# Reordering the last down-projection pass, its final RMS norm across ScalarE and VectorE, and a split store of the last row tile

A Trainium2 kernel in raw Bass, reviewed for correctness before it was run.

## The reference

~~~python
import math
import jax, jax.numpy as jnp
from jax import lax
import numpy as np
D_MODEL = 1024
BATCH = 1
SEQ = 1024
DEPTH = 1
DEC_BATCH = 8
DEC_SEQ = 8
PAST_LEN = 512
PAGE_SIZE = 128
DIFF_HEADS = 8
DIFF_HEAD_DIM = 64
DIFF_V_DIM = 2 * DIFF_HEAD_DIM
ROT_DIM = DIFF_HEAD_DIM // 4
ROPE_THETA = 500000.0
Q_BLOCK = 128
RET_HEADS = 4
RET_KEY_DIM = 256
RET_VALUE_DIM = 512
RET_THETA = 10000.0
RET_CHUNK = 128
FFN_HIDDEN = ((8 * D_MODEL // 3 + 255) // 256) * 256
NORM_EPS = 1e-5
NEG_INF = -1e30
DIFF_QK_W = DIFF_HEADS * 2 * DIFF_HEAD_DIM
DIFF_V_W = DIFF_HEADS * DIFF_V_DIM
RET_QK_W = RET_HEADS * RET_KEY_DIM
RET_V_W = RET_HEADS * RET_VALUE_DIM
IN_WIDTHS = (DIFF_QK_W, DIFF_QK_W, DIFF_V_W, RET_QK_W, RET_QK_W, RET_V_W, RET_V_W, D_MODEL, D_MODEL)
IN_W = sum(IN_WIDTHS)
kernel_name = "hybrid_diffattn_retention_decode_step"
F32 = jnp.float32
def rms_norm(x, g):
    xf = x.astype(F32)
    y = xf * lax.rsqrt(jnp.mean(xf * xf, axis=-1, keepdims=True) + NORM_EPS)
    return (y * g.astype(F32)).astype(x.dtype)
def rms_plain(xf):
    return xf * lax.rsqrt(jnp.mean(xf * xf, axis=-1, keepdims=True) + NORM_EPS)
def partial_rope(x, pos):
    half = ROT_DIM // 2
    freqs = jnp.exp(-math.log(ROPE_THETA) * jnp.arange(half, dtype=F32) * (2.0 / ROT_DIM))
    ang = pos[:, None] * freqs[None, :]
    cos = jnp.cos(ang)[None, :, None, None, :]
    sin = jnp.sin(ang)[None, :, None, None, :]
    xf = x.astype(F32)
    x1 = xf[..., :half]
    x2 = xf[..., half:ROT_DIM]
    out = jnp.concatenate([x1 * cos - x2 * sin, x2 * cos + x1 * sin, xf[..., ROT_DIM:]], axis=-1)
    return out.astype(x.dtype)
def ret_rotate(x, pos):
    half = RET_KEY_DIM // 2
    angle = jnp.exp(-math.log(RET_THETA) * jnp.linspace(0.0, 1.0, half, dtype=F32))
    ang = pos[:, None] * angle[None, :]
    cos = jnp.cos(ang)[None, :, None, :]
    sin = jnp.sin(ang)[None, :, None, :]
    xf = x.astype(F32).reshape(x.shape[:-1] + (half, 2))
    xe, xo = xf[..., 0], xf[..., 1]
    out = jnp.stack([xe * cos - xo * sin, xo * cos + xe * sin], axis=-1).reshape(x.shape)
    return out.astype(x.dtype)
def project_in(xn, w_in, pos):
    B, T = xn.shape[:2]
    splits = [int(s) for s in np.cumsum(IN_WIDTHS)[:-1]]
    qa, ka, va, qr, kr, vr, gr, gate_a, gate_b = jnp.split(xn @ w_in, splits, axis=-1)
    qa = partial_rope(qa.reshape(B, T, DIFF_HEADS, 2, DIFF_HEAD_DIM), pos)
    ka = partial_rope(ka.reshape(B, T, DIFF_HEADS, 2, DIFF_HEAD_DIM), pos)
    va = va.reshape(B, T, DIFF_HEADS, DIFF_V_DIM)
    qr = ret_rotate(qr.reshape(B, T, RET_HEADS, RET_KEY_DIM), pos)
    kr = ret_rotate(kr.reshape(B, T, RET_HEADS, RET_KEY_DIM), pos) * (RET_KEY_DIM ** -0.5)
    vr = vr.reshape(B, T, RET_HEADS, RET_VALUE_DIM)
    return qa, ka, va, qr, kr, vr, gr, gate_a, gate_b
def diff_scores(q, k, v, mask, lam):
    s = jnp.einsum('bqhcd,bkhcd->bhcqk', q, k).astype(F32) * (DIFF_HEAD_DIM ** -0.5)
    s = jnp.where(mask[None, None, None], s, NEG_INF)
    p = jax.nn.softmax(s, axis=-1)
    w = p[:, :, 0] - lam * p[:, :, 1]
    return jnp.einsum('bhqk,bkhe->bqhe', w.astype(v.dtype), v)
def diff_attn_prompt(q, k, v, lam):
    B, T = q.shape[:2]
    nb = T // Q_BLOCK
    qb = q.reshape(B, nb, Q_BLOCK, DIFF_HEADS, 2, DIFF_HEAD_DIM).swapaxes(0, 1)
    kpos = jnp.arange(T)
    def one_block(args):
        qi, bi = args
        qpos = bi * Q_BLOCK + jnp.arange(Q_BLOCK)
        return diff_scores(qi, k, v, qpos[:, None] >= kpos[None, :], lam)
    ob = lax.map(one_block, (qb, jnp.arange(nb)))
    return ob.swapaxes(0, 1).reshape(B, T, DIFF_HEADS, DIFF_V_DIM)
def diff_attn_sample(q, k_new, v_new, k_cache, v_cache, page_table, lam):
    DB, T = q.shape[:2]
    k_past = k_cache[page_table].reshape(DB, -1, DIFF_HEADS, 2, DIFF_HEAD_DIM)
    v_past = v_cache[page_table].reshape(DB, -1, DIFF_HEADS, DIFF_V_DIM)
    P = k_past.shape[1]
    k_all = jnp.concatenate([k_past, k_new], axis=1)
    v_all = jnp.concatenate([v_past, v_new], axis=1)
    mask = jnp.concatenate([jnp.ones((T, P), bool), jnp.tril(jnp.ones((T, T), bool))], axis=1)
    return diff_scores(q, k_all, v_all, mask, lam)
def ret_chunk(S, q, k, v, log_gamma):
    C = q.shape[1]
    idx = jnp.arange(C, dtype=F32)
    rel = idx[:, None] - idx[None, :]
    decay = jnp.where(rel >= 0, jnp.exp(log_gamma[:, None, None] * jnp.maximum(rel, 0.0)), 0.0)
    qk = jnp.einsum('bihd,bjhd->bhij', q, k) * decay[None]
    o = jnp.einsum('bhij,bjhe->bihe', qk, v)
    q_dec = jnp.exp((idx[:, None] + 1.0) * log_gamma[None, :])
    o = o + jnp.einsum('bihd,bhde->bihe', q * q_dec[None, :, :, None], S)
    k_dec = jnp.exp((C - 1.0 - idx)[:, None] * log_gamma[None, :])
    S_new = jnp.exp(C * log_gamma)[None, :, None, None] * S + jnp.einsum('bjhd,bjhe->bhde', k * k_dec[None, :, :, None], v)
    return S_new, o
def retention_prompt(q, k, v, log_gamma):
    B, T = q.shape[:2]
    nc = T // RET_CHUNK
    def chunks(x):
        return x.astype(F32).reshape((B, nc, RET_CHUNK) + x.shape[2:]).swapaxes(0, 1)
    S0 = jnp.zeros((B, RET_HEADS, RET_KEY_DIM, RET_VALUE_DIM), F32)
    S, o = lax.scan(lambda S, c: ret_chunk(S, c[0], c[1], c[2], log_gamma), S0, (chunks(q), chunks(k), chunks(v)))
    return S, o.swapaxes(0, 1).reshape(B, T, RET_HEADS, RET_VALUE_DIM)
def merge_out(oa, orr, gr, gate_a, gate_b, b_gate, subln_g, lam_init, w_pa, w_pb, w_o):
    B, T = oa.shape[:2]
    dtype = gr.dtype
    a = (rms_plain(oa.astype(F32)) * subln_g.astype(F32) * (1.0 - lam_init)).reshape(B, T, DIFF_V_W).astype(dtype)
    r = rms_plain(orr.astype(F32)).reshape(B, T, RET_V_W).astype(dtype) * jax.nn.silu(gr)
    ba, bb = jnp.split(b_gate, 2)
    m = jax.nn.sigmoid(gate_a + ba) * (a @ w_pa) + jax.nn.sigmoid(gate_b + bb) * (r @ w_pb)
    return m @ w_o
def swiglu(x, w_gu, w_down):
    g, u = jnp.split(x @ w_gu, 2, axis=-1)
    return (jax.nn.silu(g) * u) @ w_down
def setup_inputs(seed: int = 0) -> dict:
    key = jax.random.key(seed)
    ks = jax.random.split(key, 24)
    n_pages = PAST_LEN // PAGE_SIZE
    n_used = DEC_BATCH * n_pages
    n_phys = n_used + n_used // 4
    page_table = jax.random.permutation(ks[0], n_phys)[:n_used].reshape(DEC_BATCH, n_pages).astype(jnp.int32)
    def nrm(k, shape, scale):
        return scale * jax.random.normal(k, shape, F32)
    return {
        "x_prompt": nrm(ks[1], (BATCH, SEQ, D_MODEL), 1.0),
        "x_sample": nrm(ks[2], (DEC_BATCH, DEC_SEQ, D_MODEL), 1.0),
        "cache_k": nrm(ks[3], (DEPTH, n_phys, PAGE_SIZE, DIFF_HEADS, 2, DIFF_HEAD_DIM), 1.0),
        "cache_v": nrm(ks[4], (DEPTH, n_phys, PAGE_SIZE, DIFF_HEADS, DIFF_V_DIM), 1.0),
        "state_ret": nrm(ks[5], (DEPTH, DEC_BATCH, RET_HEADS, RET_KEY_DIM, RET_VALUE_DIM), 0.5),
        "page_table": page_table,
        "norm_mix_g": 1.0 + nrm(ks[6], (DEPTH, D_MODEL), 0.02),
        "w_in": nrm(ks[7], (DEPTH, D_MODEL, IN_W), D_MODEL ** -0.5),
        "b_gate": nrm(ks[8], (DEPTH, 2 * D_MODEL), 0.02),
        "lambda_q1": nrm(ks[9], (DEPTH, DIFF_HEAD_DIM), 0.1),
        "lambda_k1": nrm(ks[10], (DEPTH, DIFF_HEAD_DIM), 0.1),
        "lambda_q2": nrm(ks[11], (DEPTH, DIFF_HEAD_DIM), 0.1),
        "lambda_k2": nrm(ks[12], (DEPTH, DIFF_HEAD_DIM), 0.1),
        "subln_g": 1.0 + nrm(ks[13], (DEPTH, DIFF_V_DIM), 0.02),
        "w_pa": nrm(ks[14], (DEPTH, DIFF_V_W, D_MODEL), DIFF_V_W ** -0.5),
        "w_pb": nrm(ks[15], (DEPTH, RET_V_W, D_MODEL), RET_V_W ** -0.5),
        "w_o": nrm(ks[16], (DEPTH, D_MODEL, D_MODEL), D_MODEL ** -0.5),
        "norm_ffn_g": 1.0 + nrm(ks[17], (DEPTH, D_MODEL), 0.02),
        "w_gu": nrm(ks[18], (DEPTH, D_MODEL, 2 * FFN_HIDDEN), D_MODEL ** -0.5),
        "w_down": nrm(ks[19], (DEPTH, FFN_HIDDEN, D_MODEL), FFN_HIDDEN ** -0.5),
        "norm_final_g": 1.0 + nrm(ks[20], (D_MODEL,), 0.02),
    }
def reference(x_prompt, x_sample, cache_k, cache_v, state_ret, page_table,
              norm_mix_g, w_in, b_gate, lambda_q1, lambda_k1, lambda_q2, lambda_k2,
              subln_g, w_pa, w_pb, w_o, norm_ffn_g, w_gu, w_down, norm_final_g):
    T_p = x_prompt.shape[1]
    T_s = x_sample.shape[1]
    past = page_table.shape[1] * cache_k.shape[2]
    pos_p = jnp.arange(T_p, dtype=F32)
    pos_s = jnp.arange(T_s, dtype=F32) + past
    log_gamma = jnp.log(1.0 - jnp.exp2(-5.0 - jnp.arange(RET_HEADS, dtype=F32)))
    hp, hs = x_prompt, x_sample
    kp_l, vp_l, sp_l, ks_l, vs_l, ss_l = [], [], [], [], [], []
    for l in range(DEPTH):
        lam_init = 0.8 - 0.6 * math.exp(-0.3 * l)
        lam = (jnp.exp(jnp.sum(lambda_q1[l].astype(F32) * lambda_k1[l].astype(F32)))
               - jnp.exp(jnp.sum(lambda_q2[l].astype(F32) * lambda_k2[l].astype(F32))) + lam_init)
        xn = rms_norm(hp, norm_mix_g[l])
        qa, ka, va, qr, kr, vr, gr, g_a, g_b = project_in(xn, w_in[l], pos_p)
        oa = diff_attn_prompt(qa, ka, va, lam)
        s_p, orr = retention_prompt(qr, kr, vr, log_gamma)
        hp = hp + merge_out(oa, orr, gr, g_a, g_b, b_gate[l], subln_g[l], lam_init, w_pa[l], w_pb[l], w_o[l])
        hp = hp + swiglu(rms_norm(hp, norm_ffn_g[l]), w_gu[l], w_down[l])
        kp_l.append(ka)
        vp_l.append(va)
        sp_l.append(s_p.astype(x_prompt.dtype))
        xn = rms_norm(hs, norm_mix_g[l])
        qa, ka, va, qr, kr, vr, gr, g_a, g_b = project_in(xn, w_in[l], pos_s)
        oa = diff_attn_sample(qa, ka, va, cache_k[l], cache_v[l], page_table, lam)
        s_s, orr = ret_chunk(state_ret[l].astype(F32), qr.astype(F32), kr.astype(F32), vr.astype(F32), log_gamma)
        hs = hs + merge_out(oa, orr, gr, g_a, g_b, b_gate[l], subln_g[l], lam_init, w_pa[l], w_pb[l], w_o[l])
        hs = hs + swiglu(rms_norm(hs, norm_ffn_g[l]), w_gu[l], w_down[l])
        ks_l.append(ka)
        vs_l.append(va)
        ss_l.append(s_s.astype(state_ret.dtype))
    y_prompt = rms_norm(hp, norm_final_g)
    y_sample = rms_norm(hs, norm_final_g)
    return (y_prompt, y_sample, jnp.stack(kp_l), jnp.stack(vp_l), jnp.stack(sp_l),
            jnp.stack(ks_l), jnp.stack(vs_l), jnp.stack(ss_l))
_drawn_inputs = setup_inputs
def setup_inputs(seed=0):
    import zlib
    import numpy as np
    out = dict(_drawn_inputs(seed))
    spreads = {}
    factors = {'b_gate': 8.0,
     'lambda_q1': 8.0,
     'lambda_k1': 8.0,
     'subln_g': 6.538,
     'norm_ffn_g': 4.284,
     'norm_final_g': 2.957}
    for name, (base, spread) in spreads.items():
        noise = np.random.default_rng([zlib.crc32(name.encode()), seed]).standard_normal(out[name].shape)
        drawn = base * np.exp(spread * noise) if base else spread * noise
        out[name] = __import__('jax').numpy.asarray(drawn.astype(out[name].dtype))
    for name, factor in factors.items():
        out[name] = (out[name] * factor).astype(out[name].dtype)
    return out
~~~

## The kernel before

This version passed the check below.

Parts that the change does not touch are left out, as marked.

~~~python
import math
from contextlib import ExitStack
import numpy as np
import concourse.bass as bass
from concourse import mybir
F = mybir.dt.float32
R = mybir.dt.float32r
I32 = mybir.dt.int32
BF = mybir.dt.bfloat16
ALU = mybir.AluOpType
ACT = mybir.ActivationFunctionType
AX = mybir.AxisListType
D = 1024
TP = 1024
DB, DS = 8, 8
TS = DB * DS
T = TP + TS
NT = TP // 128 + 1
SAMPLE = NT - 1
KD = D // 128
PAST, PAGE = 512, 128
NPG = PAST // PAGE
N_PHYS = 40
DH, DHD, DV = 8, 64, 128
RH, RK, RV = 4, 256, 512
CH = 128
NC = TP // CH
FFN = 2816
NEG = -1e30
EPS = 1e-5
LAM_INIT = 0.8 - 0.6 * math.exp(-0.3 * 0)
WN = 512
N_TM = 14
N_FM = 8
N_GU = FFN // 256
DOWN_K = [8, 8, 6]
CHUNKS = [(0, 384), (384, 384), (768, 320)]
RING = 6
QA, KA, VA, QR, KR, VR = 0, 1024, 2048, 3072, 4096, 5120
PW = N_TM * WN
G_R, G_A, G_B = 0, 2048, 3072
W_TM, W_FM = 0, N_TM
W_PA = W_FM + N_FM
W_PB = W_PA + 2
W_O = W_PB + 4
W_GU = W_O + 2
W_DN = W_GU + N_GU
N_W = W_DN + 2 * len(DOWN_K)
W_NK = [KD] * W_DN + [k for k in DOWN_K for _ in range(2)]
PAIRS = FFN // 128
HT, HC = T // 2, T // 4
SLOTS = KD
FRONT = 3
OPERANDS = {True: ("A11", "A12", "A21", "A22"), False: ("A11", "S2", "A12", "S3", "S1", "A22", "S4")}
V_STEPS = {True: ("g", "h"), False: ("u2", "c11", "g", "u3", "c22", "u4", "c21", "h1", "c12", "g2", "h")}
S_STEPS = {True: ("sig",), False: ("p1", "sig", "sig2")}
V_LAST = ("g0", "h0", "g1", "h1", "g", "h")
S_LAST = ("sig0", "sig1", "sig")
def v_names(n):
    return V_LAST if n == PAIRS - 1 else V_STEPS[plain(n)]
def s_names(n):
    return S_LAST if n == PAIRS - 1 else S_STEPS[plain(n)]
def pair_bank(n, block, c):
    if n == PAIRS - 1:
        return 4 + 2 * c + block if c < 2 else block
    return RING + c if n == 0 and block == 0 and c < 2 else 3 * block + c
def plain(n):
    return n < FRONT or n == PAIRS - 1
def operand(n, name=None):
    return sum(len(OPERANDS[plain(m)]) for m in range(n)) + (OPERANDS[plain(n)].index(name) if name else 0)
def v_step(n, name):
    return len(BY_DVE) + sum(len(v_names(m)) for m in range(n)) + v_names(n).index(name) + 1
def s_step(n, name):
    return sum(len(s_names(m)) for m in range(n)) + s_names(n).index(name) + 1
N_OPERANDS = operand(PAIRS)
DN_PART = [(0, 2), (2, 3), (3, NT)]
LAST_ORDER = [*range(NT - 2), SAMPLE, NT - 2]
def dn_place(w, t):
    return banks_before(w) + (LAST_ORDER.index(t) if w == N_W - 1 else t)
BY_DVE = [5, 6, 7]
PIECES = 2 * KD - len(BY_DVE) - 4
def split_count(w, h):
    if w == 0:
        return 4 * (h + 1) - (len(BY_DVE) if h else 0)
    return KD - len(BY_DVE) + 4 * (h + 1) if w == 1 else PIECES + 2 * w + h + 1
def tile_no(w):
    return w - N_GU if w >= W_DN else w
def rows(t):
    return TS if t == SAMPLE else 128
def banks_before(w):
    n = 0
    for v in range(w):
        if v == W_GU:
            n += 2 * NT
        n += 0 if W_GU <= v < W_DN else NT if v < W_FM or W_O <= v < W_GU or v >= W_DN else 12
    return n + (2 * NT if w == W_GU else 0)
class Count:
    def __init__(self, sem):
        self.sem, self.n, self.i, self.per = sem, 0, None, 0
    def loop(self, i, per):
        self.i, self.per, self.at = i, per, self.n
    def end(self, rounds):
        assert self.n - self.at == self.per, (self.n - self.at, self.per)
        self.n = self.at + self.per * rounds
        self.i = None
    def value(self):
        return self.n if self.i is None else self.i * self.per + self.n
# ... lines 108 to 112 left out
def hybrid_layer(nc, x_prompt, x_sample, cache_k, cache_v, state_ret, page_table, norm_mix_g, w_in, b_gate,
                 lambda_q1, lambda_k1, lambda_q2, lambda_k2, subln_g, w_pa, w_pb, w_o, norm_ffn_g, w_gu,
                 w_down, norm_final_g, c_ident, c_rope_diff, c_rope_ret, c_causal, c_comb,
                 c_ret, c_ret_new, c_ret_qdec,
                 y_prompt, y_sample, k_prompt, v_prompt, ret_prompt, k_sample, v_sample, ret_sample):
    ctx = ExitStack()
    sb = lambda name, shape, dt=F, st=ctx: st.enter_context(nc.sbuf_tensor(name, shape, dt))
    sem = lambda name: ctx.enter_context(nc.semaphore(name))
    proj = nc.dram_tensor("proj", [T, PW], F).ap()
    gates = nc.dram_tensor("gates", [4 * D, T], F).ap()
    a_t = nc.dram_tensor("a_t", [D, T], F).ap()
    r_t = nc.dram_tensor("r_t", [2 * D, T], F).ap()
    h_t = nc.dram_tensor("h_t", [FFN, T], F).ap()
    ident = sb("ident", [128, 128])
    gain = sb("gain", [128, T])
    rope_diff = sb("rope_diff", [128, NT, 2, 16])
    stage = [sb(f"stage{h}", [128, KD // 2, WN]) for h in range(2)]
# ... lines 130 to 133 left out
    ss = sb("ss", [128, NT])
    rstd = sb("rstd", [128, NT])
    newton = sb("newton", [128, NT])
    ones = sb("ones", [128, 1])
# ... lines 138 to 161 left out
    x_rows = acc1[:, :].rearrange("p (t d) -> p t d", d=D)
    h_rows = acc2[:, :].rearrange("p (t d) -> p t d", d=D)
    m_t = acc2[:, 0:KD * T].rearrange("p (k n) -> p k n", n=T)
    psum = ctx.enter_context(nc.psum_tensor("psum", [128, 8, 512], F))
# ... lines 166 to 236 left out
    def gpsimd_program(pool):
# ... lines 238 to 295 left out
        for w in range(W_DN, N_W):
            first = {W_DN: operand(PAIRS - 1), W_DN + 1: N_OPERANDS}
            split(w, w % 2, W_NK[w], used=None if w in first else banks_before(w - 1), done=first.get(w),
                  no=tile_no(w), loaded=32 * W_GU + 64 * N_GU + 32 * (w - W_DN))
    def norm_no(tag, t):
        return LAST_ORDER.index(t) if tag == "final" else t
    def act_square(act, tag, src, t):
        p, squares = rows(t), norm_sems[tag]["squares"]
        if norm_no(tag, t):
            act.wait_ge(squares, norm_no(tag, t))
        nc.scalar.activation(edge[0:p, 2176:3200], src[0:p, t, :], ACT.Square,
                             accum_out=ss[0:p, t:t + 1]).then_inc(squares, 1)
    def act_deviation(act, tag, t):
        p, s = rows(t), norm_sems[tag]
        act.wait_ge(s["variance"], norm_no(tag, t) + 1)
        nc.scalar.activation(rstd[0:p, t:t + 1], ss[0:p, t:t + 1], ACT.Sqrt).then_inc(s["deviation"], 1)
    def dve_rstd(dve, tag, t):
        p, s = rows(t), norm_sems[tag]
        v, y, z = ss[0:p, t:t + 1], rstd[0:p, t:t + 1], newton[0:p, t:t + 1]
        dve.wait_ge(s["squares"], norm_no(tag, t) + 1)
        nc.vector.tensor_scalar(v, v, 1.0 / D, EPS, ALU.mult, ALU.add).then_inc(s["variance"], 1)
        dve.wait_ge(s["deviation"], norm_no(tag, t) + 1)
        dstep.done(nc.vector.reciprocal(y, y))
        dstep.wait(dve)
# ... lines 320 to 329 left out
    def dve_scale_tile(dve, tag, src, t, place=None):
# ... lines 331 to 333 left out
        nc.vector.scalar_tensor_tensor(scaled_rows(tag, t), src[0:p, t, :], rstd[0:p, t:t + 1], gain[0:p, 0:D], ALU.mult,
                                       ALU.mult).then_inc(s["scaled"], 1)
    def pe_norm_tile(pe, tag, t, place):
        p, (full, free, bank) = rows(t), norm_banks[tag]
        pe.wait_ge(norm_sems[tag]["scaled"], t + 1)
        for b in range(2):
            g = place(b)
# ... lines 341 to 347 left out
    def act_high_tile(act, tag, t, place, xh, xs, bs=range(2)):
        for b in bs:
# ... lines 350 to 353 left out
            nc.scalar.copy(xh[:, 4 * b:4 * b + 4, t * 128:t * 128 + rows(t)],
                           transposed(tag, g, t)).then_inc(norm_sems[tag]["high"], 1)
    def dve_low_tile(dve, tag, t, place, xh, xl, xs):
        for b in range(2):
            g = place(b)
            dve.wait_ge(norm_sems[tag]["high"], 2 * t + b + 1)
            ks = slice(4 * b, 4 * b + 4)
            high = xh[:, ks, t * 128:t * 128 + rows(t)].bitcast(F)
# ... lines 362 to 365 left out
    def pe_token_tile(pe, xh, xl, xs, s, split, g, nk=KD, ready=None, ahead=None, behind=None, steps=None, pieces=False,
                      inside=None):
        for t, ks in steps or [(t, range(nk)) for t in range(NT)]:
            count, bank = g(t)
            if ks[0] == 0:
                if ahead is not None:
                    ahead(t)
                pe.wait_ge(bank_free, count + 1)
            for k in ks:
                if inside is not None and (t, k) in inside:
# ... lines 376 to 395 left out
    def pe_feature_tile(pe, xh, xl, s, split, g, order=range(4), free=None, ready=None, beside=None):
        for j, m in enumerate(order):
            for c in range(3):
                count, bank = g(3 * j + c)
                if c == 0:
                    pe.wait_ge(bank_free, count + 3)
            for k in range(KD):
                if beside is not None:
# ... lines 404 to 417 left out
    def sp_load_gain(sp, g):
        sp.dma_start(gain[:, 0:D], g.partition_broadcast(128)).then_inc(gain_loaded, 16)
    X_GROUPS = [1, 1, NT - 2]
    def x_group(t):
        return min(t, 2)
    def token_rows(x, xs, t):
        return x[0, t * 128:(t + 1) * 128, :] if t < SAMPLE else xs.rearrange("b t d -> (b t) d")
    def sp_project(sp):
        def load_x(t):
            sp.dma_start(x_rows[0:rows(t), t, :], token_rows(x_prompt, x_sample, t)).then_inc(x_loaded[x_group(t)], 16)
        load_x(0)
        sp_load_gain(sp, norm_mix_g[0])
# ... lines 430 to 471 left out
        for s in range(3):
            sp.wait_ge(stored[s], 16 * (1 + N_TM * NT // 3))
        sp_gates(sp)
    VR_I = 5
    G_TM = 0
# ... lines 477 to 493 left out
    def act_project(act):
# ... lines 495 to 522 left out
        with act.Fori(0, W_KR // 2) as i:
            for u in range(2 * NT):
# ... lines 525 to 527 left out
                slot = edge[0:rows(t), u % 3 * WN:(u % 3 + 1) * WN]
                nc.scalar.copy(slot, psum[0:rows(t), g % RING, :]).then_inc(raw_ready, 1)
                if t == SAMPLE:
                    act.wait_ge(raw_ready, i * (2 * NT) + (u + 1))
                    nc.scalar.copy(edge[0:TS, 2560:3072], psum[TS:2 * TS, g % RING, :]).then_inc(half_ready, 1)
                    act.wait_ge(half_ready, i * 2 + (u // NT + 1))
                else:
# ... lines 535 to 541 left out
    def dve_project(dve):
# ... lines 543 to 590 left out
        def copies(first, n):
            with dve.Fori(first, first + n) as i:
                for j in range(2):
                    combine(i, NT * j + SAMPLE, i * 2 + (j + 1)).then_inc(roped, 1)
        rotations(0, 2, rotate_diff, 0)
        copies(2, 1)
# ... lines 597 to 602 left out
    NQ = TP // 128
    STEPS = DH * NQ
    HALF = TP // 2
    VR_UNITS = 4 * NT
    G_VR = 2 * NT * VR_I
    SB_, TB, XB, VB = 0, 4, 5, 6
# ... lines 609 to 649 left out
    X_AT = {}
# ... lines 651 to 657 left out
    X_LAST = ("O", 2 * DH - 1)
    X_ORDER = [("K", 0), ("Q", 0)] + [X_AT[n] for n in range(STEPS) if n in X_AT] + [X_LAST]
    X_LOADS = [x for x in X_ORDER if x[0] != "O"]
# ... lines 661 to 664 left out
    AHEAD, TAIL = 12, 6
    N_GROUPS = VR_UNITS * KD
# ... lines 667 to 678 left out
    UNITS_OF = {n: [u for u in range(VR_UNITS) if unit_beat(u) == n] for n in range(-1, STEPS + 1)}
# ... lines 680 to 697 left out
    def sp_vr_attention(sp):
# ... lines 699 to 710 left out
        def copy_rows(n):
# ... lines 712 to 716 left out
            out = dst_new if t == SAMPLE else dst[t * 128:(t + 1) * 128, :]
            sp.dma_start(out, proj[t * 128:t * 128 + rows(t), col:col + D]).then_inc(copied, 16)
        for m in range(2, 4):
            sp_load_qk(sp, m)
# ... lines 721 to 999 left out
    W_KR, W_VR = 6, 10
    G_KR = NT * W_KR
    DEC_AHEAD, DEC_BEAT = 8, 35
    assert DEC_AHEAD + DEC_BEAT * DB == VR_UNITS * KD
    ST, SN, PT_, BM, BQ = 0, 1, 2, 4, 5
    PAGES_OUT = NPG + 1
# ... lines 1006 to 1055 left out
    def pe_token_groups(pe, w0):
        for u in range(VR_UNITS):
            w, t, g = w0 + u // NT, u % NT, NT * w0 + u
            if u >= 2 or w0 != W_KR:
                pe.wait_ge(bank_free, RING + g - 1)
            for k in range(KD):
                if t == 0 and k % 4 == 0:
# ... lines 1063 to 1156 left out
    def pe_kr_decode(pe):
# ... lines 1158 to 1217 left out
        project(4)
        pe.wait_ge(bank_free, RING + G_KR)
        pe.wait_ge(new_loaded, 48)
        for b, x in enumerate((k_new, q_new)):
# ... lines 1222 to 1362 left out
    KT = RK // 128
    VT = RV // 128
    CHB = RH * NC
    BT, BO, BU, BR, BG, BN, BA = 0, 1, 2, 3, 4, 6, 7
    ROWS = 4 * N_FM
    LAG, BEAT = 4 * 24, 21
    G_FM = banks_before(W_FM)
# ... lines 1370 to 1455 left out
    QUAD_BANKS = (BO, BR, BN, BA)
    QUAD_AT = {}
# ... lines 1458 to 1461 left out
    STORE_AT = {at + 8 + 2 * j: (n // 2, j) for at, n in QUAD_AT.items() if n % 2 for j in range(4)}
    RELOAD_AT = {at + 9: (g + 1, j) for at, (g, j) in STORE_AT.items()}
    HIGH_AT = [3, 6, 15, 16, 18, 20, 22]
    LOW_AT = [5, 8, 17, 18, 20, 22, 23]
    LOAD_AT = {11: 3, 13: 4, 20: 5, 22: 6, 23: 7}
# ... lines 1467 to 1621 left out
    def pe_gates(pe):
# ... lines 1623 to 1675 left out
        def last_row():
            row = ROWS - 1
            w, m, s = W_FM + row // 4, row % 4, row // 4 % 2
            for k in range(KD):
                for c, (a, width) in enumerate(CHUNKS):
# ... lines 1681 to 1683 left out
                    elif k == 0:
                        pe.wait_ge(bank_free, RING + G_FM + gate_holder(q) + 1)
                    sample_piece(row, 3 * k + c)
                    for n, (wt, x) in enumerate(((w_h, xt_h1), (w_h, xt_l1), (w_l, xt_h1))):
# ... lines 1688 to 1694 left out
        def gate_groups():
            for q in range(3 * ROWS - 3):
# ... lines 1697 to 1702 left out
                else:
                    pe.wait_ge(bank_free, RING + G_FM + q - 1)
                for k in range(KD):
                    sample_piece(row, 8 * c + k)
# ... lines 1707 to 1789 left out
    def act_gates(act):
# ... lines 1791 to 1808 left out
        def unit(q):
# ... lines 1810 to 1823 left out
            else:
# ... lines 1825 to 1829 left out
                nc.scalar.activation(edge[:, row % 2 * T + a:row % 2 * T + a + width], psum[:, gate_bank(q), 0:width],
                                     ACT.Sigmoid, bias=bias[:, row - 16:row - 15]).then_inc(bank_free, 1)
                if c == 2:
                    act.wait_ge(bank_free, RING + G_FM + q + 1)
                    act.sem_inc(gate_ready, 1)
        def gate_steps():
# ... lines 1836 to 2018 left out
    h_keep = nc.dram_tensor("h_keep", [T, D], F).ap()
# ... lines 2020 to 2027 left out
    READ_BY = {"A11": "c11", "S2": "u2", "A12": "c11", "S3": "u3", "S1": "u4", "A22": "c21", "S4": "c12"}
# ... lines 2029 to 2066 left out
    T_SUM_AT = {(0, "g"): 0, (0, "h"): 1, (1, "g"): 2, (1, "h"): 3}
    T_LOW_AT = {(0, "h"): 0, (1, "g"): 1, (1, "h"): 2, (2, "g"): 3}
# ... lines 2069 to 2077 left out
    SG = 2 * T
    G_M, G_O, G_O1 = banks_before(W_PA), banks_before(W_O), banks_before(W_O) + NT
    G_GU, G_DN = banks_before(W_GU), banks_before(W_DN)
    N_MERGE = 3
    UNITS = D // 128
# ... lines 2083 to 2129 left out
    def sp_finish(sp):
# ... lines 2131 to 2151 left out
        for t in range(NT):
            sp.dma_start(h_rows[0:rows(t), t, :], token_rows(x_prompt, x_sample, t)).then_inc(x_loaded[x_group(t)], 16)
        load_pair(sp, 0)
        load_pair(sp, 1)
        for t in range(NT):
            sp.wait_ge(norm_sems["ffn"]["scaled"], t + 1)
            sp.dma_start(h_keep[t * 128:t * 128 + rows(t), :], h_rows[0:rows(t), t, :]).then_inc(copied, 16)
        for s in range(2):
            sp.sem_inc(h_stored[s], 16)
# ... lines 2161 to 2163 left out
        for n in range(PAIRS):
# ... lines 2165 to 2168 left out
            if n == PAIRS - 2:
                load_w(sp, W_DN)
        def load_rows(t):
            sp.dma_start(h_rows[0:rows(t), t, :], h_keep[t * 128:t * 128 + rows(t), :]).then_inc(x_loaded[x_group(t)], 16)
        def load_h(c, t):
            n, nk, k0 = c * NT + t, DOWN_K[c], sum(DOWN_K[:c])
# ... lines 2175 to 2178 left out
                             "(k p) n -> p k n", p=128)).then_inc(xin_loaded[n % 2], 16)
        sp.wait_ge(op_split, operand(PAIRS - 1))
        sp.wait_ge(h_stored[0], 16 * (1 + KD // 2))
        sp.wait_ge(h_stored[1], 16 * (1 + KD // 2))
        load_h(0, 0)
        sp.wait_ge(op_done, operand(PAIRS - 1))
        sp.wait_ge(copied, 16 * 3 * NT)
        for t in range(2):
            load_rows(t)
        for s in range(2):
            sp.wait_ge(h_stored[s], 16 * (PAIRS // 2 + (s == 0)))
        for t in range(1, SAMPLE):
            load_h(0, t)
            load_rows(t + 1)
        store_h(PAIRS - 1)
        load_w(sp, W_DN + 1)
        sp.wait_ge(h_stored[1], 16 * (PAIRS // 2 + 1))
        load_h(0, SAMPLE)
        sp.wait_ge(xt_ready, (N_MERGE + 1) * KD + NT)
        sp_load_gain(sp, norm_final_g)
        load_w(sp, W_DN + 2)
        for c in range(1, len(DOWN_K)):
            for t in range(NT):
                load_h(c, t)
                if t == 3:
                    load_w(sp, W_DN + 2 * c + 1)
            if c + 1 < len(DOWN_K):
                load_w(sp, W_DN + 2 * c + 2)
        for t in LAST_ORDER:
            sp.wait_ge(norm_sems["final"]["scaled"], norm_no("final", t) + 1)
            sp.dma_start(token_rows(y_prompt, y_sample, t), h_rows[0:rows(t), t, :]).then_inc(copied, 16)
        for s in range(2):
            sp.wait_ge(a_stored[s], 16 * DH)
        sp.wait_ge(copied, 16 * 4 * NT)
    def pe_finish(pe):
        with pe.Fori(0, N_MERGE) as i:
            for j in range(2):
                pe_feature_tile(pe, xt_h2, xt_l2, j, i * 4 + split_count(W_PA + j, 0),
                                lambda c: (i * 24 + (G_M + 12 * j + c), (G_M + 12 * j + c) % RING),
                                free=xt_free if j else None,
                                ready=None if j else lambda k: (xt_ready, i * KD + (k + 1)))
        pe_token_tile(pe, xt_h2, xt_l2, xs_hl2, 0, split_count(W_O, 0), lambda t: (G_O + t, (G_O + t) % RING),
                      steps=[(t, range(KD - 1)) for t in range(2)] + [(t, [KD - 1]) for t in range(2)]
                      + [(t, range(KD)) for t in range(2, NT)],
                      ready=lambda t, k: (xt_ready, N_MERGE * KD + k + 1) if t == 0 else None)
        def behind(t):
            if t >= 2:
                pe_norm_tile(pe, "ffn", t - 2, lambda b: o1_place("N", t - 2, b))
        pe_token_tile(pe, xt_h2, xt_l2, xs_hl2, 1, split_count(W_O + 1, 0), lambda t: (o1_place("O", t), o1_place("O", t) % RING),
                      behind=behind)
        def plain_pair(n):
            for block, names in enumerate((("A11", "A12"), ("A21", "A22"))):
                if n == 0 and block == 0:
                    first_gate()
                    continue
                if n:
                    pe.wait_ge(v_done, v_step(n - 1, "g" if block == 0 and plain(n - 1) else "h" if plain(n - 1) else "c12"))
                for k in range(KD):
                    o = operand(n, names[k // 4])
                    if k % 4 == 0:
                        pe.wait_ge(op_split, o + 1)
                    for i, (w, x) in enumerate(((op_h, xt_h2), (op_h, xt_l2), (op_l, xt_h2))):
                        for c, (a, width) in enumerate(CHUNKS):
                            last = nc.tensor.matmul(psum[:, pair_bank(n, block, c), 0:width], w(o)[:, k % 4, :], x[:, k, a:a + width],
                                                    start=k == 0 and i == 0, stop=k == KD - 1 and i == 2)
                    if k % 4 == 3:
                        last.then_inc(op_done, 1)
        def product(n, name, x):
# ... lines 2247 to 2253 left out
            for c in range(2):
                at = slice(HC * c, HC * (c + 1))
                for k in range(4):
                    for i, (w, low) in enumerate(((op_h, False), (op_h, True), (op_l, False))):
                        last = nc.tensor.matmul(psum[:, 2 * (no % 4) + c, 0:HC], w(o)[:, k, :], x_piece(x, k, low)[:, at],
                                                start=k == 0 and i == 0, stop=k == 3 and i == 2)
# ... lines 2260 to 2270 left out
        def piece(n, block, c, ks):
            a, width = CHUNKS[c]
            for k in ks:
                o = operand(n, (("A11", "A12"), ("A21", "A22"))[block][k // 4])
                if c == 0 and k % 4 == 0:
                    pe.wait_ge(op_split, o + 1)
                for i, (w, x) in enumerate(((op_h, xt_h2), (op_h, xt_l2), (op_l, xt_h2))):
                    last = nc.tensor.matmul(psum[:, pair_bank(n, block, c), 0:width], w(o)[:, k % 4, :], x[:, k, a:a + width],
                                            start=k == 0 and i == 0, stop=k == KD - 1 and i == 2)
            return last
        def first_gate():
            pe.wait_ge(bank_free, RING + o1_place("N", 2, 1) + 1)
            piece(0, 0, 0, range(KD))
            behind(NT)
            pe.wait_ge(bank_free, RING + o1_place("N", 5, 1) + 1)
            piece(0, 0, 1, range(4))
            behind(NT + 1)
            piece(0, 0, 1, range(4, KD))
            pe.wait_ge(bank_free, RING + G_GU)
            for h in range(2):
                piece(0, 0, 2, range(4 * h, 4 * h + 4)).then_inc(op_done, 1)
        def last_pair(n):
            for c, read in enumerate(("u3", "u4", "c21")):
                pe.wait_ge(v_done, v_step(n - 1, read))
                for block in range(2):
# ... lines 2296 to 2309 left out
        for w in range(W_DN, N_W):
            c, n = divmod(w - W_DN, 2)
            pe_token_tile(pe, xt_h2, xt_l2, xs_hl2, w % 2, split_count(tile_no(w), 0), lambda t: (dn_place(w, t), dn_place(w, t) % RING), DOWN_K[c],
                          steps=[(t, range(DOWN_K[c])) for t in LAST_ORDER] if w == N_W - 1 else None,
                          ahead=last_pair_read if w == W_DN else None,
                          ready=lambda t, k: (xt_ready, (N_MERGE + 1) * KD + c * NT + t + 1) if k == 0 and n == 0 else None)
    def act_half(act, g, n):
        act.wait_ge(bank_full, g + 1)
        nc.scalar.copy(edge[0:TS, 2560:3072], psum[TS:2 * TS, g % RING, :]).then_inc(half_ready, 1)
        act.wait_ge(half_ready, n)
    def act_finish(act):
        for q in range(1, N_MERGE + 1):
            for k in range(KD):
                act_refill(act, q, k)
        act_half(act, G_O + SAMPLE, N_TM + 1)
        def high_operand(q):
            made = op_after(q)
# ... lines 2327 to 2342 left out
        for t in range(NT + 2):
            if t == SAMPLE:
                act.wait_ge(norm_sems["ffn"]["squares"], t)
                act_half(act, o1_place("O", t), N_TM + 2)
            if 1 <= t <= NT:
                act_deviation(act, "ffn", t - 1)
            if t < NT:
                act.wait_ge(bank_free, RING + o1_place("O", t) + 1)
                act_square(act, "ffn", h_rows, t)
            if t >= 2:
                act_high_tile(act, "ffn", t - 2, lambda b: o1_place("N", t - 2, b), xt_h2, xs_hl2)
# ... lines 2354 to 2357 left out
        def plain_gate(n):
            act.wait_ge(op_done, operand(n, "A12") + 1)
            if n:
                act.wait_ge(v_done, v_step(n - 1, "h"))
            for c, (a, width) in enumerate(CHUNKS):
                last = nc.scalar.activation(edge[:, a:a + width], psum[:, pair_bank(n, 0, c), 0:width], ACT.Sigmoid)
            last.then_inc(s_done, 1)
# ... lines 2365 to 2380 left out
                if plain(n) and name == "A22" and (n, "h") in T_LOW_AT:
                    high_sums(T_LOW_AT[n, "h"])
                if not plain(n) and name == "A11":
                    first_product(n)
                if not plain(n) and name == "A12":
                    fast_gate(n)
                if not plain(n) and name == "S4":
                    second_gate(n)
                high_operand(operand(n, name))
        def high(c, t):
            n, nk = c * NT + t, DOWN_K[c]
            if c == 0:
                act.wait_ge(op_done, operand(PAIRS - 1) + (4 if t > 5 else t // 3 + 1))
            else:
                act.wait_ge(bank_full, banks_before(W_DN + 2 * c - 1) + t + 1)
            act.wait_ge(xin_loaded[n % 2], 16 * (N_MERGE * KD // 3 + n // 2 + 1))
            dst = xs_hl2[:, 0:nk, 0:TS] if t == SAMPLE else xt_h2[:, 0:nk, t * 128:(t + 1) * 128]
            nc.scalar.copy(dst, xin(n, nk * rows(t)).rearrange("p (k n) -> p k n", k=nk)).then_inc(xh_ready, 1)
        act.wait_ge(v_done, v_step(PAIRS - 2, "h"))
        for c, (a, width) in enumerate(CHUNKS):
            act.wait_ge(op_done, operand(PAIRS - 1) + c + 1)
            nc.scalar.activation(edge[:, a:a + width], psum[:, pair_bank(PAIRS - 1, 0, c), 0:width], ACT.Sigmoid).then_inc(s_done, 1)
            for t in range(*DN_PART[c]):
                high(0, t)
        for w in range(W_DN, N_W):
            c, n = divmod(w - W_DN, 2)
            g = banks_before(w)
            if n and c + 1 < len(DOWN_K):
                for t in range(NT - 1):
                    high(c + 1, t)
            if w == N_W - 1:
                for t in range(NT - 2):
                    act.wait_ge(bank_free, RING + g + t + 1)
                    act_square(act, "final", h_rows, t)
                    if t:
                        act_deviation(act, "final", t - 1)
                act.wait_ge(norm_sems["final"]["squares"], NT - 2)
            act_half(act, dn_place(w, SAMPLE), N_TM + 3 + w - W_DN)
            if n and c + 1 < len(DOWN_K):
                high(c + 1, SAMPLE)
        act_deviation(act, "final", LAST_ORDER[-3])
        for t in LAST_ORDER[-2:]:
            act.wait_ge(bank_free, RING + dn_place(N_W - 1, t) + 1)
            act_square(act, "final", h_rows, t)
            act_deviation(act, "final", t)
    def dve_finish(dve):
        dve.wait_ge(state_stored, 16 * RH)
        for q in range(N_MERGE):
            for f in range(UNITS):
                n = q * UNITS + f
                if f == UNITS - 1:
                    for k in range(KD - 1):
                        dve_refill(dve, q + 1, k)
                dve.wait_ge(sg_loaded, 16 * (n + 1))
                for c, (a, width) in enumerate(CHUNKS):
                    g = G_M + 3 * n + c
                    dve.wait_ge(bank_full, g + 1)
                    gate = edge[:, SG + a:SG + a + width]
                    nc.vector.tensor_tensor(gate if q else m_t[:, f, a:a + width], psum[:, g % RING, 0:width], gate,
                                            ALU.mult).then_inc(bank_free, 1)
                if f == UNITS - 1 and q + 1 < N_MERGE:
                    dve_refill(dve, q + 1, KD - 1)
                dve.wait_ge(bank_free, RING + G_M + 3 * (n + 1))
                if q:
                    nc.vector.tensor_tensor(m_t[:, f, :], m_t[:, f, :], edge[:, SG:SG + T], ALU.add).then_inc(merged, 1)
                else:
                    dve.sem_inc(merged, 1)
                if f == UNITS - 1 and q + 1 == N_MERGE:
                    dve_refill(dve, q + 1, KD - 1)
        def add_rows(t, n, g, half):
            h = h_rows[0:rows(t), t, n * WN:(n + 1) * WN]
            dve.wait_ge(bank_full, g + 1)
            if t == SAMPLE:
                dve.wait_ge(half_ready, half)
                dstep.done(nc.vector.tensor_tensor(h, h, edge[0:TS, 2560:3072], ALU.add))
                dstep.wait(dve)
            nc.vector.tensor_tensor(h, h, psum[0:rows(t), g % RING, :], ALU.add).then_inc(bank_free, 1)
        for t in range(NT):
            dve.wait_ge(x_loaded[x_group(t)], 2 * X_GROUPS[x_group(t)] * 16)
            add_rows(t, 0, G_O + t, N_TM + 1)
        dve.wait_ge(gain_loaded, 32)
        for t in range(NT + 2):
            if t < NT:
                add_rows(t, 1, o1_place("O", t), N_TM + 2)
            if 1 <= t <= NT:
                dve_rstd(dve, "ffn", t - 1)
                dve_scale_tile(dve, "ffn", h_rows, t - 1, lambda b: o1_place("N", t - 3, b))
            if t >= 2:
                dve_low_tile(dve, "ffn", t - 2, lambda b: o1_place("N", t - 2, b), xt_h2, xt_l2, xs_hl2)
        def sum_t(k):
            if k == 0:
                dve.wait_ge(copied, 16 * 3 * NT)
                dve.wait_ge(bank_full, banks_before(W_GU))
            for t, name in ((1, "B11"), (3, "B12"), (4, "B21"), (2, "B22")):
# ... lines 2475 to 2505 left out
        def plain_steps(n, name):
# ... lines 2507 to 2512 left out
            if name == "A22":
# ... lines 2514 to 2516 left out
                h = edge[:, T * (1 + n % 2):T * (2 + n % 2)]
                for c, (a, width) in enumerate(CHUNKS):
                    last = nc.vector.tensor_tensor(h[:, a:a + width], psum[:, pair_bank(n, 1, c), 0:width], edge[:, a:a + width],
                                                   ALU.mult)
# ... lines 2521 to 2570 left out
        def low(c, t):
            n, nk = c * NT + t, DOWN_K[c]
            dve.wait_ge(xh_ready, (N_MERGE + 1) * KD + n + 1)
            src = xin(n, nk * rows(t)).rearrange("p (k n) -> p k n", k=nk)
            if t == SAMPLE:
                dst, high = xs_hl2[:, 0:nk, TS:2 * TS], xs_hl2[:, 0:nk, 0:TS]
            else:
                dst, high = xt_l2[:, 0:nk, t * 128:(t + 1) * 128], xt_h2[:, 0:nk, t * 128:(t + 1) * 128]
            nc.vector.tensor_tensor(dst, src, high.bitcast(F), ALU.subtract).then_inc(xt_ready, 1)
        n = PAIRS - 1
        h = edge[:, T * (1 + n % 2):T * (2 + n % 2)]
        dve.wait_ge(h_stored[n % 2], 16 * (1 + n // 2))
        for c, (a, width) in enumerate(CHUNKS):
            dve.wait_ge(s_done, s_step(n, S_LAST[c]))
            nc.vector.tensor_tensor(edge[:, a:a + width], psum[:, pair_bank(n, 0, c), 0:width], edge[:, a:a + width],
                                    ALU.mult).then_inc(v_done, 1)
            dve.wait_ge(op_done, operand(n) + (c + 1 if c < 2 else 4))
            dve.wait_ge(v_done, v_step(n, V_LAST[2 * c]))
            nc.vector.tensor_tensor(h[:, a:a + width], psum[:, pair_bank(n, 1, c), 0:width], edge[:, a:a + width],
                                    ALU.mult).then_inc(v_done, 1)
            if c < 2:
                for t in range(*DN_PART[c]):
                    low(0, t)
        for w in range(W_DN, N_W):
            c, n = divmod(w - W_DN, 2)
            for t in LAST_ORDER if w == N_W - 1 else range(NT):
                if c == 0 and n == 0 and t + 3 < NT:
                    low(0, t + 3)
                if w == W_DN:
                    dve.wait_ge(x_loaded[x_group(t)], 3 * X_GROUPS[x_group(t)] * 16)
                add_rows(t, n, dn_place(w, t), N_TM + 3 + w - W_DN)
                if n and c + 1 < len(DOWN_K):
                    low(c + 1, t)
                if w == N_W - 1:
                    if t == 0:
                        dve.wait_ge(gain_loaded, 48)
                    if norm_no("final", t):
                        finish_rows(dve, LAST_ORDER[norm_no("final", t) - 1])
        finish_rows(dve, LAST_ORDER[-1])
    def finish_rows(dve, t):
        dve_rstd(dve, "final", t)
        h = h_rows[0:rows(t), t, :]
        nc.vector.scalar_tensor_tensor(h, h, rstd[0:rows(t), t:t + 1], gain[0:rows(t), 0:D], ALU.mult,
                                       ALU.mult).then_inc(norm_sems["final"]["scaled"], 1)
    @block.gpsimd
    def _(pool):
        gpsimd_program(pool)
    @block.sync
    def _(sp):
        sp_project(sp)
        sp_finish(sp)
    @block.tensor
    def _(pe):
        pe_project(pe)
        pe_finish(pe)
    @block.scalar
    def _(act):
        act_project(act)
        act_finish(act)
    @block.vector
    def _(dve):
        dve_project(dve)
        dve_finish(dve)
    ctx.close()
def tables():
    f = np.float32
    pos = np.concatenate([np.arange(TP), np.tile(np.arange(DS) + PAST, DB)]).astype(f)
    pad = np.concatenate([pos, np.zeros(NT * 128 - T, f)])
    def tiles(x):
        return np.ascontiguousarray(x.reshape(NT, 128, *x.shape[1:]).swapaxes(0, 1))
    def exp(arg):
        return np.exp(arg.astype(f).astype(np.float64)).astype(f)
    freq = exp(f(-math.log(500000.0)) * np.arange(8, dtype=f) * f(2.0 / 16))
    ang = (pad[:, None] * freq[None, :]).astype(f).astype(np.float64)
# ... lines 2645 to 2677 left out
_INS = ["x_prompt", "x_sample", "cache_k", "cache_v", "state_ret", "page_table", "norm_mix_g", "w_in", "b_gate",
        "lambda_q1", "lambda_k1", "lambda_q2", "lambda_k2", "subln_g", "w_pa", "w_pb", "w_o", "norm_ffn_g",
        "w_gu", "w_down", "norm_final_g"]
_OUTS = [(1, TP, D), (DB, DS, D), (1, 1, TP, DH, 2, DHD), (1, 1, TP, DH, DV), (1, 1, RH, RK, RV),
         (1, DB, DS, DH, 2, DHD), (1, DB, DS, DH, DV), (1, DB, RH, RK, RV)]
def kernel(**inputs):
# ... lines 2684 to 2687 left out
    for name, a in [*((n, inputs[n]) for n in _INS), *tables().items()]:
        a = np.ascontiguousarray(a)
        arrays[f"in_{name}_dram"] = a
        args.append(nc.dram_tensor(f"in_{name}_dram", a.shape, mybir.dt.from_np(a.dtype), kind="ExternalInput").ap())
    for i, shape in enumerate(_OUTS):
        args.append(nc.dram_tensor(f"out_{i}_dram", shape, F, kind="ExternalOutput").ap())
# ... lines 2694 to 2697 left out
~~~

## The change

The change shortens the tail of the kernel. The small sample tile moves from second-to-last to sixth in `LAST_ORDER`, so that full prompt tiles follow it. ScalarE handles every tile of the last pass in one uniform loop: half copy if sample, square, deviation. VectorE finishes the second-to-last tile before it adds the last one. The last tile is scaled and stored in two column halves, so that the first store starts while the second half is still being scaled.

~~~diff
--- before.py
+++ after.py
@@ -73,9 +73,9 @@
 def s_step(n, name):
     return sum(len(s_names(m)) for m in range(n)) + s_names(n).index(name) + 1
 N_OPERANDS = operand(PAIRS)
 DN_PART = [(0, 2), (2, 3), (3, NT)]
-LAST_ORDER = [*range(NT - 2), SAMPLE, NT - 2]
+LAST_ORDER = [*range(NT - 4), SAMPLE, *range(NT - 4, NT - 1)]
 def dn_place(w, t):
     return banks_before(w) + (LAST_ORDER.index(t) if w == N_W - 1 else t)
 BY_DVE = [5, 6, 7]
 PIECES = 2 * KD - len(BY_DVE) - 4
@@ -2205,12 +2205,18 @@
             if c + 1 < len(DOWN_K):
                 load_w(sp, W_DN + 2 * c + 2)
         for t in LAST_ORDER:
             sp.wait_ge(norm_sems["final"]["scaled"], norm_no("final", t) + 1)
-            sp.dma_start(token_rows(y_prompt, y_sample, t), h_rows[0:rows(t), t, :]).then_inc(copied, 16)
+            if t == LAST_ORDER[-1]:
+                for n in range(2):
+                    at = slice(n * D // 2, (n + 1) * D // 2)
+                    sp.wait_ge(norm_sems["final"]["scaled"], NT + n)
+                    sp.dma_start(token_rows(y_prompt, y_sample, t)[:, at], h_rows[0:rows(t), t, at]).then_inc(copied, 16)
+            else:
+                sp.dma_start(token_rows(y_prompt, y_sample, t), h_rows[0:rows(t), t, :]).then_inc(copied, 16)
         for s in range(2):
             sp.wait_ge(a_stored[s], 16 * DH)
-        sp.wait_ge(copied, 16 * 4 * NT)
+        sp.wait_ge(copied, 16 * (4 * NT + 1))
     def pe_finish(pe):
         with pe.Fori(0, N_MERGE) as i:
             for j in range(2):
                 pe_feature_tile(pe, xt_h2, xt_l2, j, i * 4 + split_count(W_PA + j, 0),
@@ -2407,20 +2413,16 @@
             g = banks_before(w)
             if n and c + 1 < len(DOWN_K):
                 for t in range(NT - 1):
                     high(c + 1, t)
-            if w == N_W - 1:
-                for t in range(NT - 2):
-                    act.wait_ge(bank_free, RING + g + t + 1)
-                    act_square(act, "final", h_rows, t)
-                    if t:
-                        act_deviation(act, "final", t - 1)
-                act.wait_ge(norm_sems["final"]["squares"], NT - 2)
-            act_half(act, dn_place(w, SAMPLE), N_TM + 3 + w - W_DN)
+            if w < N_W - 1:
+                act_half(act, dn_place(w, SAMPLE), N_TM + 3 + w - W_DN)
             if n and c + 1 < len(DOWN_K):
                 high(c + 1, SAMPLE)
-        act_deviation(act, "final", LAST_ORDER[-3])
-        for t in LAST_ORDER[-2:]:
+        for n, t in enumerate(LAST_ORDER):
+            if t == SAMPLE:
+                act.wait_ge(norm_sems["final"]["squares"], n)
+                act_half(act, dn_place(N_W - 1, t), N_TM + 3 + N_W - 1 - W_DN)
             act.wait_ge(bank_free, RING + dn_place(N_W - 1, t) + 1)
             act_square(act, "final", h_rows, t)
             act_deviation(act, "final", t)
     def dve_finish(dve):
@@ -2597,22 +2599,26 @@
                 if c == 0 and n == 0 and t + 3 < NT:
                     low(0, t + 3)
                 if w == W_DN:
                     dve.wait_ge(x_loaded[x_group(t)], 3 * X_GROUPS[x_group(t)] * 16)
+                if w == N_W - 1 and t == LAST_ORDER[-1]:
+                    finish_rows(dve, LAST_ORDER[-2])
                 add_rows(t, n, dn_place(w, t), N_TM + 3 + w - W_DN)
                 if n and c + 1 < len(DOWN_K):
                     low(c + 1, t)
                 if w == N_W - 1:
                     if t == 0:
                         dve.wait_ge(gain_loaded, 48)
-                    if norm_no("final", t):
+                    if norm_no("final", t) and t != LAST_ORDER[-1]:
                         finish_rows(dve, LAST_ORDER[norm_no("final", t) - 1])
-        finish_rows(dve, LAST_ORDER[-1])
-    def finish_rows(dve, t):
+        finish_rows(dve, LAST_ORDER[-1], 2)
+    def finish_rows(dve, t, parts=1):
         dve_rstd(dve, "final", t)
-        h = h_rows[0:rows(t), t, :]
-        nc.vector.scalar_tensor_tensor(h, h, rstd[0:rows(t), t:t + 1], gain[0:rows(t), 0:D], ALU.mult,
-                                       ALU.mult).then_inc(norm_sems["final"]["scaled"], 1)
+        for n in range(parts):
+            at = slice(n * D // parts, (n + 1) * D // parts)
+            h = h_rows[0:rows(t), t, at]
+            nc.vector.scalar_tensor_tensor(h, h, rstd[0:rows(t), t:t + 1], gain[0:rows(t), at], ALU.mult,
+                                           ALU.mult).then_inc(norm_sems["final"]["scaled"], 1)
     @block.gpsimd
     def _(pool):
         gpsimd_program(pool)
     @block.sync
~~~

## The check

The check is the build for the chip, then a run in the instruction-level simulator with its race detector on. The run must end, and the outputs must be finite and agree with the reference within bounds. The ways it can end:

A. it passes
B. a data race: two accesses to the same memory (SBUF, PSUM or DRAM) that nothing orders, a PSUM bank conflict among them
C. a semaphore race: a wait that different increments can meet, or an increment or clear that is not ordered with a wait and can change what the wait sees
D. deadlock or hang: instructions wait on each other for ever, whether the build finds the cycle, the simulator stops, or the run times out
E. NaN or inf turns up in an output or on the way
F. wrong values: finite, but they differ from the reference by more than the check allows
G. a read of memory that was never written or still holds another tile's data, or an access out of bounds
H. the build refuses the kernel: no space, an operand or instruction that the hardware rules do not allow, or a check of the builder such as low-precision accumulation
I. the chip stops the program with an error

## The review, before the run

With `NT = 9` and `SAMPLE = 8`, `LAST_ORDER` goes from `[0..6, 8, 7]` to `[0,1,2,3,4,8,5,6,7]`. The sample tile now has index 5.

**ScalarE against VectorE around the sample tile (least trusted).** Both queues run in program order, so the two programs can be laid side by side.

ScalarE now does the following for each `n, t`:
- for the sample tile, wait on `squares` and then `act_half`;
- wait on `bank_free`;
- `act_square`;
- `act_deviation`, which begins with `act.wait_ge(s["variance"], norm_no(tag, t) + 1)`.

At n = 4, t = 4, ScalarE therefore waits for `variance >= 5`. The half copy comes only in the next trip, n = 5.

VectorE increments `variance` only in `dve_rstd`, called from `finish_rows`. In the loop it runs `add_rows(t, ...)` first and then `finish_rows(dve, LAST_ORDER[norm_no("final", t) - 1])`.
- After `add_rows(4)` it finishes tile 3, which brings `variance` to 4.
- Next is t = 8. `add_rows(8)` executes `dve.wait_ge(half_ready, half)` with half = 14 + 3 + 5 = 22.
- Only after that add does it call `finish_rows(4)`, the fifth `variance` increment.

Increment 22 of `half_ready` comes only from the last `act_half`. Each `act_half` waits for its own number right after its increment, so 21 stand before it: 14 from the projection, 2 from `W_O`, 5 from the earlier down passes. ScalarE is at `variance >= 5` with 4 counted. VectorE is at `half_ready >= 22` with 21 counted. Each needs what stands behind the other's wait, and no third engine increments either semaphore.

The old code avoided this. It issued `act_deviation(act, "final", t - 1)` one tile late, did `act_half`, and only then ran `act_deviation(act, "final", LAST_ORDER[-3])`. The ffn loop keeps the same order: `act_half` for the sample tile comes before `act_deviation(act, "ffn", t - 1)`.

For the other tiles, `act_deviation(n)` waits for VectorE to pass `add_rows(n+1)`. That needs only `bank_full` from TensorE, so the uniform loop is harmless there.

**PSUM banks.** TensorE steps, `dn_place`, and the VectorE loop all use `LAST_ORDER`. Positions and `bank_free` counts therefore agree. TensorE can finish the pass once VectorE frees banks.

**`edge` scratch.** Squares write columns 2176:3200 and the half copy writes 2560:3072.
- The half waits for `squares >= 5`, so squares 0 to 4 are done.
- The sample's square waits for `bank_free` of its own place. VectorE increments that after it has read the half and passed `dstep.wait(dve)`.
- These accesses are ordered.

**Square chain.** `act_square` waits for `norm_no` earlier squares, and the indices rise by one per trip.

**VectorE tail.** `finish_rows(LAST_ORDER[-2])` (tile 6) runs before `add_rows(7)`. The guard `t != LAST_ORDER[-1]` stops a second call. Tile 5 is finished after `add_rows(6)`, and tile 7 last with two parts. Each tile is finished once.

**`scaled` and stores.** Eight single increments plus two give 10. SP waits for 9 and 10 with `NT + n`, and each half store matches the columns just scaled. `copied` gains one DMA, and the final wait is `16 * (4 * NT + 1)`. The slices `0:512` and `512:1024` cover D.

**Loads and gain.** `gain_loaded` 48 is waited for at t = 0, before the first `finish_rows`. The sums for tile 7 are complete before its `dve_rstd`.

**Numerics and shapes.** Each element gets the same operations as before. Splitting a per-partition scale by columns changes nothing.

The one open place is the wait cycle, and it has numbers on both sides. After tile 3 is finished, VectorE, ScalarE and SP all stand still.

Chances: A 2, B 1, C 1, D 95, E 0, F 1, G 0, H 0, I 0.
Forecast: D.

## The result

The version deadlocked.

~~~text
DeadlockException: Deadlock detected!
simulate(): machine quiescent with 18 timeline(s) still parked — deadlock:
  core 0 I-22549: parked on SemWait { wait: SyncWait { sync_type: semaphore, id: 130, ant_name: Some("variance_final"), wait_mode: sem_ge_imm, wait_value: Some(5), wait_reg: None }, receive_overhead_ns: 8 }
  core 0 I-22551: parked on DeviceAcquire { device: Engine { engine: Activation, component: WAIT_STAGE }, role: OTHER, parts: DeviceParts { mask: 65535, mode: 0 } }
  core 0 I-27927: parked on SemWait { wait: SyncWait { sync_type: semaphore, id: 138, ant_name: Some("half_ready"), wait_mode: sem_ge_imm, wait_value: Some(22), wait_reg: None }, receive_overhead_ns: 7 }
  core 0 I-27929: parked on DeviceAcquire { device: Engine { engine: DVE, component: WAIT_STAGE }, role: OTHER, parts: DeviceParts { mask: 65535, mode: 0 } }
  core 0 I-27931: parked on DeviceAcquire { device: Engine { engine: DVE, component: WAIT_STAGE }, role: OTHER, parts: DeviceParts { mask: 65535, mode: 0 } }
  core 0 I-27933: parked on DeviceAcquire { device: Engine { engine: DVE, component: WAIT_STAGE }, role: OTHER, parts: DeviceParts { mask: 65535, mode: 0 } }
  core 0 I-27935: parked on DeviceAcquire { device: Engine { engine: DVE, component: WAIT_STAGE }, role: OTHER, parts: DeviceParts { mask: 65535, mode: 0 } }
  core 0 I-27937: parked on DeviceAcquire { device: Engine { engine: DVE, component: WAIT_STAGE }, role: OTHER, parts: DeviceParts { mask: 65535, mode: 0 } }
  core 0 I-27939: parked on DeviceAcquire { device: Engine { engine: DVE, component: WAIT_STAGE }, role: OTHER, parts: DeviceParts { mask: 65535, mode: 0 } }
  core 0 I-27941: parked on DeviceAcquire { device: Engine { engine: DVE, component: WAIT_STAGE }, role: OTHER, parts: DeviceParts { mask: 65535, mode: 0 } }
  core 0 I-27943: parked on DeviceAcquire { device: Engine { engine: DVE, component: WAIT_STAGE }, role: OTHER, parts: DeviceParts { mask: 65535, mode: 0 } }
  core 0 I-27951: parked on DeviceAcquire { device: Engine { engine: DVE, component: ISSUE_QUEUE }, role: OTHER, parts: DeviceParts { mask: 65535, mode: 0 } }
  core 0 I-28005: parked on SemWait { wait: SyncWait { sync_type: semaphore, id: 97, ant_name: Some("barrier_Pool_Activation_PE_DVE_SP_release"), wait_mode: sem_ge_imm, wait_value: Some(1), wait_reg: None }, receive_overhead_ns: 12 }
  core 0 I-28011: parked on SemWait { wait: SyncWait { sync_type: semaphore, id: 96, ant_name: Some("barrier_Pool_Activation_PE_DVE_SP_gather"), wait_mode: sem_ge_imm, wait_value: 
~~~

## The repair

A later version passed the same check. Against the failing version:

~~~diff
--- before.py
+++ after.py
@@ -2416,21 +2416,25 @@
                     high(c + 1, t)
             if w < N_W - 1:
                 act_half(act, dn_place(w, SAMPLE), N_TM + 3 + w - W_DN)
             if n and c + 1 < len(DOWN_K):
                 high(c + 1, SAMPLE)
         for n, t in enumerate(LAST_ORDER):
             if t == SAMPLE:
                 act.wait_ge(norm_sems["final"]["squares"], n)
                 act_half(act, dn_place(N_W - 1, t), N_TM + 3 + N_W - 1 - W_DN)
+            if t == LAST_ORDER[-1]:
+                act_deviation(act, "final", LAST_ORDER[-2])
             act.wait_ge(bank_free, RING + dn_place(N_W - 1, t) + 1)
             act_square(act, "final", h_rows, t)
-            act_deviation(act, "final", t)
+            if n and t != LAST_ORDER[-1]:
+                act_deviation(act, "final", LAST_ORDER[n - 1])
+        act_deviation(act, "final", LAST_ORDER[-1])
     def dve_finish(dve):
         dve.wait_ge(state_stored, 16 * RH)
         for q in range(N_MERGE):
             for f in range(UNITS):
                 n = q * UNITS + f
                 if f == UNITS - 1:
                     for k in range(KD - 1):
                         dve_refill(dve, q + 1, k)
                 dve.wait_ge(sg_loaded, 16 * (n + 1))
~~~

## Why

**The fault.** The new ScalarE loop for the final norm runs three steps in each trip: the `bank_free` wait, the square, then `act_deviation(act, "final", t)` for the same tile. For the sample tile, `act_half` comes at the head of the trip. Except for the last two places, VectorE finishes a tile only after adding the next one: `finish_rows(dve, LAST_ORDER[norm_no("final", t) - 1])` stands after `add_rows`. The two orders conflict around the sample tile.

`LAST_ORDER` is `[0,1,2,3,4,8,5,6,7]`, so tile 4 has index 4 and the sample, tile 8, has index 5.

ScalarE, in code order:
1. Trip n = 4: square of tile 4, then `act.wait_ge(s["variance"], norm_no(tag, t) + 1)`, which is variance >= 5.
2. Trip n = 5: `act_half`, which makes the 22nd `half_ready` increment.

VectorE, in code order:
1. `add_rows(4)`, then the finish of tile 3, which makes the fourth variance increment.
2. `add_rows(8)`, which waits for `half_ready` >= 14 + 3 + 5 = 22.
3. The finish of tile 4, which makes the fifth variance increment.

ScalarE waits at its step 1 for VectorE's step 3. VectorE waits at its step 2 for ScalarE's step 2. Each holder stands behind the other engine's wait, and both queues run in order.

The message shows both ends: `variance_final` parked with `wait_value: Some(5)` and `half_ready` parked with `wait_value: Some(22)`. The instructions parked at Activation and DVE wait stages are queued behind them.

**What did not cause it.** Moving the sample from index 7 to index 5 of `LAST_ORDER` only sets the number. With the old order the same loop would stop at tile 6, whose deviation needs variance 7. That is reasoned from the code and not run. The two-part scaling, the split store, the `copied` total and VectorE's early finish of tile 6 stay unchanged in the version that passed.

**The repair.** Trip n, for n from 1 to 7, now ends with `act_deviation(act, "final", LAST_ORDER[n - 1])`, one tile late. In trip 5 the half copy runs first, which frees `add_rows(8)`. VectorE then starts the finish of tile 4 and raises variance to 5; ScalarE's wait for 5 now stands behind the half copy, so it can be met. This removes the cycle itself and does not merely quiet the check. The old final-norm code and the ffn loop also put the half copy before the preceding tile's deviation, though they run that deviation before the sample's square.

Two further lines follow from delaying the deviation:
- `if t == LAST_ORDER[-1]` puts tile 6's deviation ahead of the `bank_free` wait for tile 7. VectorE runs `finish_rows(dve, LAST_ORDER[-2])` before `add_rows(7)`, and `dve_rstd` waits there for that deviation. Left behind the `bank_free` wait, it would close a second cycle. That variant was not run.
- The last `act_deviation(act, "final", LAST_ORDER[-1])`, after the loop, supplies the deviation that no later trip would make.

**Not settled.** The message gives the values waited for, not the counts reached. The 4 and 21 come from the code, and some of the earlier `half_ready` increments lie in the projection. The message is also cut off. The two barrier waits look like a consequence, but it does not say which engines hold them.

## On a chip

A chip would hang as well: ScalarE and VectorE run their queues in order, and neither wait could ever be met, so the execute would end in a timeout. This rests on the code and on the Trainium skill's "Debugging Trainium Hangs", which lists an unsatisfiable set of semaphore waits as a cause of hangs; no chip run is shown.

## The review in hindsight

The review forecast D and named both waits with the values the tool printed, variance 5 and `half_ready` 22. The deciding step was to write out the two programs around the sample tile: `act_deviation` of tile 4 against the half copy of the next trip on ScalarE, and `add_rows(8)` against `finish_rows(4)` on VectorE. The comparison with the old loop and the ffn loop, which put `act_half` before the preceding tile's deviation, pointed at what the repair does.

One sentence is too general: "`act_deviation(n)` waits for VectorE to pass `add_rows(n+1)`" does not hold for the last two places. Tile 6 is finished before `add_rows(7)`, and tile 7 after its own add. This makes those waits easier to meet in the failing version, so the conclusion stands. It is the detail that matters once the deviation is delayed, because the repair needs a special case there.

## What to carry to other kernels

When two engines exchange several semaphores per trip and one side runs a stage a tile behind, write both instruction orders next to each other around every special tile and check that no wait stands before an increment that the other side needs in order to reach the increment which meets that wait. Folding a delayed step into the same trip of a tidier loop is a change of order, even when every count still adds up. If a step is delayed again, check the last tiles separately, where the other engine may have stopped lagging.
